# A change to a kernel

A Trainium2 kernel in Tile. Each change is traced through the code before it is run; then its result is given, and at the end why.

## The inputs

From the reference program:

~~~python
D_MODEL = 2048
BATCH = 1
SEQ = 256
DEPTH = 1
EPS = 1e-6
ROPE_THETA = 500000.0
HEAD_DIM = 128
ROPE_DIM = HEAD_DIM // 4
GDN_HEADS = 8
GDN_DK = HEAD_DIM
GDN_DV = HEAD_DIM
GDN_CONV = 4
GDN_CHUNK = 64
NSA_HEADS = 16
NSA_GROUPS = 2
NSA_HPG = NSA_HEADS // NSA_GROUPS
NSA_DK = HEAD_DIM
CMP_LEN = 32
CMP_STRIDE = 16
CMP_HIDDEN = 256
SLC_LEN = 64
SLC_TOPK = 16
WIN = 512
NSA_QBLOCK = 64
PEER_HEADS = 8
PEER_NKEYS = 128
PEER_EXPERTS = PEER_NKEYS * PEER_NKEYS
PEER_QDIM = 256
PEER_TOPK = 16
PEER_TOKBLOCK = 128
GDN_QK_W = GDN_HEADS * GDN_DK
GDN_V_W = GDN_HEADS * GDN_DV
NSA_Q_W = NSA_HEADS * NSA_DK
NSA_KV_W = NSA_GROUPS * NSA_DK
IN_WIDTHS = (GDN_QK_W, GDN_QK_W, GDN_V_W, GDN_V_W, GDN_HEADS, GDN_HEADS,
             NSA_Q_W, NSA_KV_W, NSA_KV_W, NSA_KV_W, NSA_KV_W, NSA_KV_W, NSA_KV_W, 3 * NSA_HEADS,
             D_MODEL, D_MODEL)
D_IN = 2 * GDN_QK_W + 2 * GDN_V_W + 2 * GDN_HEADS + NSA_Q_W + 6 * NSA_KV_W + 3 * NSA_HEADS + 2 * D_MODEL
NEG = -1e30
~~~

The reference program's inputs, by name, type and shape:

~~~text
x: float32 [1, 256, 2048]
c: float32 [1, 2048]
positions: int32 [1, 256]
ada_w: float32 [1, 2048, 12288]
ada_b: float32 [1, 12288]
norm1_w: float32 [1, 2048]
norm2_w: float32 [1, 2048]
w_in: float32 [1, 2048, 11840]
gdn_conv_w: float32 [1, 4, 3072]
gdn_A_log: float32 [1, 8]
gdn_dt_bias: float32 [1, 8]
gdn_norm_w: float32 [1, 128]
cmp_pos_k: float32 [1, 32, 128]
cmp_w1_k: float32 [1, 4096, 256]
cmp_w2_k: float32 [1, 256, 128]
cmp_pos_v: float32 [1, 32, 128]
cmp_w1_v: float32 [1, 4096, 256]
cmp_w2_v: float32 [1, 256, 128]
w_branch_gdn: float32 [1, 1024, 2048]
w_branch_nsa: float32 [1, 2048, 2048]
w_out: float32 [1, 2048, 2048]
peer_wq: float32 [1, 2048, 2048]
peer_keys1: float32 [1, 8, 128, 128]
peer_keys2: float32 [1, 8, 128, 128]
peer_u: float32 [1, 16384, 2048]
peer_v: float32 [1, 16384, 2048]
final_norm_w: float32 [2048]
~~~

## The kernel

This version passes the check below. Parts that the changes do not touch are left out, as marked.

~~~python
from contextlib import ExitStack
import numpy as np
import concourse.bass as bass
from concourse import mybir
F32 = mybir.dt.float32
F32R = mybir.dt.float32r
BF = mybir.dt.bfloat16
I32 = mybir.dt.int32
U32 = mybir.dt.uint32
AF = mybir.ActivationFunctionType
OP = mybir.AluOpType
AX = mybir.AxisListType
PSUM = bass.MemoryType.PSUM
DRAM = bass.MemoryType.DRAM
T = 256
D = 2048
KT = 16
EPS = 1e-6
NEG = -1e30
NHG = 8
NHN = 16
SCALE = 128 ** -0.5
_OFF = {}
# ... lines 24 to 29 left out
def _cols(n, a, w):
    return list(range(_OFF[n] + a, _OFF[n] + a + w))
# ... lines 32 to 44 left out
CHUNKS = _chunks()
WIN_AT = {}
# ... lines 47 to 50 left out
_CONSTS = {}
# ... lines 52 to 54 left out
    same = ch[:, None] == ch[None, :]
    parts = []
    def add(name, a):
        a = np.asarray(a, np.float32).reshape(128, -1)
        _CONSTS[name] = (sum(p.shape[1] for p in parts), a.shape[1])
        parts.append(a)
# ... lines 61 to 86 left out
CONSTS = _const_array()
def _ktiled(w, width):
    K, N = w.shape
    return w.reshape(K // 256, 2, 128, N // width, width).transpose(3, 0, 2, 1, 4).reshape(-1)
# ... lines 91 to 129 left out
def flat(ap, off, *dims):
    return bass.AP(tensor=ap.tensor, offset=ap.offset + off, ap=[list(x) for x in dims])
FLY = 4
NMIX = 2
AHEAD = 2
NMORE = 6
PACE = 4.5
PACE2 = 3.3
G2PACE = 4.4
RPACE = 2.0
NSPL = 5
NRAW = 4
LAG = 0.5
NLAST = 4
LANES = 4
PAIR = 2
NO1 = 4
TKT = 2
GEND = 20.0
NPAIR = 3
ZPACE = 5.0
NGT = 3
NSET = 2
WO = [(512 * j, 512) for j in range(4)]
SLICES = [(0, 1), (1, 1)] + [(2 * i, 2) for i in range(1, 8)]
PART = "ma0 mb0 ma1 mb1 ma2".split()
ORDER = "vcvs h1 h2 h3 h4 h5 h6 h7 ma0 mb0 kskw vw ma1 mb2 mb1 ma2".split()
CMP_AT = "h2 h3 h4 h5 h6 h7 kskw vw".split()
COVER_N = [["ma3"], ["mb3", "wg0"], ["wg1", "wg2"], ["wg3"]]
class Stop(Exception):
    pass
class Times:
    TABLES = {AF.Silu: 1, AF.Sigmoid: 2, AF.Exp: 3, AF.Sqrt: 4, AF.Ln: 5, AF.Sin: 6, AF.Gelu_apprx_tanh: 7}
    def __init__(self):
        self.free = dict.fromkeys([*"PVSGQD", "DQ"], 0.0)
        self.by, self.ready, self.used = {}, {}, {}
        self.slots, self.array = {}, []
        self.mark, self.table = 0.0, 0
    def tile(self, key, bufs, t):
        old = self.slots.setdefault(key, [])
        n = t.tensor.name
        self.ready[n] = self.used[n] = self.used.get(old[-bufs], 0.0) if len(old) >= bufs else 0.0
        old.append(n)
    def cost(self, e, op, out, ins, kw):
# ... lines 174 to 188 left out
        if e == "G":
            return 0.1 + n * (0.0016 if op == "scalar_tensor_tensor" else 0.0025)
        more = sum(isinstance(kw.get(k), bass.AP) for k in ("bias", "scale", "accum_out"))
        return (0.05 if self.psum(ins[0]) else 0.093) + 0.093 * more + n / 1200
    def beside(self, lhsT, out):
        r, c = lhsT.start_partition(), out.start_partition()
        new = r, r + lhsT.partition_size(), c, c + out.partition_size()
        if self.array and all(new[1] <= o[0] or o[1] <= new[0] or new[3] <= o[2] or o[3] <= new[2] for o in self.array):
            self.array.append(new)
            return True
        self.array = [new]
        return False
    def psum(self, ap):
        return ap.tensor.name.startswith("ps_")
    def note(self, e, op, args, kw):
        aps = [a for a in list(args) + [v for k, v in kw.items() if k != "accum_out"] if isinstance(a, bass.AP)]
        outs, ins = aps[:1], aps[1:]
        if kw.get("accum_out") is not None:
            outs.append(kw["accum_out"])
        start = self.free[e]
        for a in ins:
# ... lines 210 to 234 left out
    def __init__(self, engine, e, times):
        self.engine, self.e, self.times = engine, e, times
    def __getattr__(self, op):
        f = getattr(self.engine, op)
        def g(*args, **kw):
            r = f(*args, **kw)
            self.times.note(self.e, op, args, kw)
            return r
        return g
class TimedPool:
    def __init__(self, pool, name, bufs, times):
        self.pool, self.name, self.bufs, self.times = pool, name, bufs, times
    def tile(self, shape, dtype, name, tag=None, bufs=None):
        kw = {}
        if tag is not None:
            kw["tag"] = tag
        if bufs is not None:
            kw["bufs"] = bufs
        t = self.pool.tile(shape, dtype, name=name, **kw)
        self.times.tile((self.name, tag or name), bufs or self.bufs, t)
        return t
class Background:
    def __init__(self, times, cap, fill, pace):
        self.times, self.cap, self.queue, self.active = times, cap, [], []
        self.fill, self.pace, self.next_fill = fill, pace, 0.0
    def now(self):
        return self.times.free["P"]
    def add(self, gen):
        self.queue.append(gen)
# ... lines 264 to 278 left out
    def until(self, test):
        n = 0
        while not test():
            n += 1
            assert n < 20000 and (self.queue or self.active)
            self.step()
            if not test():
                t = min((task[1] for task in self.active), default=0.0)
                self.times.free["P"] = max(t, self.now() + 0.1)
    def drain(self):
        self.until(lambda: not (self.queue or self.active))
class Tokens:
    def __init__(self, n):
        self.n = n
    def take(self, k=1):
        while self.n < k:
            yield
        self.n -= k
    def give(self, k=1):
        self.n += k
class Lanes:
    def __init__(self, n):
        self.free = list(range(n))
    def take(self):
        while not self.free:
            yield
        return self.free.pop(0)
    def give(self, i):
        self.free.append(i)
def build(nc, tc, A, out, dump=None, stop=None):
    dump = dump or (lambda n, a: None)
    def at(name):
        if stop == name:
            raise Stop()
# ... lines 313 to 321 left out
def _build(nc, tc, A, out, stacks, dump, at, stop_at):
    times = Times()
    V, S, G, PE, SP = (Timed(e, n, times) for e, n in (
        (nc.vector, "V"), (nc.scalar, "S"), (nc.gpsimd, "G"), (nc.tensor, "P"), (nc.sync, "Q")))
    def stack():
        stacks.append(ExitStack())
        return stacks[-1]
    def pool(st, name, bufs=1, space=None, side=None):
        kw = {}
        if space is not None:
            kw["space"] = space
        if side is not None:
            kw["side"] = side
        return TimedPool(st.enter_context(tc.tile_pool(name=name, bufs=bufs, reuse_waits="tile", **kw)), name, bufs, times)
    LEFT, RIGHT = "left", "right"
    top = stack()
    cst = pool(top, "cst", side=LEFT)
    pss = pool(top, "pss", 8, PSUM)
    dram = pool(top, "dram", 1, DRAM)
    def ps():
        return pss.tile([128, 512], F32, name="ps")
    def act(out, in_, func, bias=0.0, scale=1.0, **kw):
        return S.activation(out, in_, func, bias=bias, scale=scale, **kw)
    def acc2():
        bg.until(lambda: banks.n > 1)
        banks.n -= 2
        return [ps(), ps()]
    bg = Background(times, 9, lambda: "first" in done and next(ada_gen, None), lambda: PACE2 if "o7" in done else PACE)
    done = set()
    banks = Tokens(6)
    def wait_for(what):
        while what not in done:
            yield
    def need(*what):
        bg.until(lambda: all(w in done for w in what))
    class Stream:
        def __init__(self, jobs, nraw, nsplit, more=None, nmore=0, until=0):
            self.st = stack()
            self.raws = pool(self.st, "raws", nraw, side=LEFT)
            self.his = pool(self.st, "his", nsplit, side=LEFT)
            self.los = pool(self.st, "los", nsplit, side=LEFT)
            self.jobs, self.nraw, self.nsplit = jobs, nraw, nsplit
            self.pieces = [(i, hf) for i, j in enumerate(jobs) for hf in range(j[3] or 1)]
            self.raw, self.where, self.ready = [], [], []
            self.got = 0
            self.room, self.open_raw = [(self.raws, nraw), (more, nmore)], [0, 0]
            self.until = until
            self.open_cut = 0
            self.held = False
            self.hold = False
        def load(self):
            while len(self.raw) < len(self.jobs):
                early = len(self.raw) < self.until
                which = [i for i in ((1, 0) if early else (0,)) if self.open_raw[i] < self.room[i][1]]
                if not which:
                    break
                src, off, n, _, *stride = self.jobs[len(self.raw)]
                r = self.room[which[0]][0].tile([128, 1024], F32, name="raw", bufs=self.room[which[0]][1])
                SP.dma_start(r[:, :n], flat(src, off, (stride[0] if stride else n, 128), (1, n)))
                self.raw.append(r)
                self.where.append(which[0])
                self.open_raw[which[0]] += 1
        def advance(self, busy):
            self.load()
            while len(self.ready) < len(self.pieces):
# ... lines 387 to 397 left out
                h = self.his.tile([128, 512], F32R, name="whi")
                l = self.los.tile([128, 512], F32R, name="wlo")
# ... lines 400 to 406 left out
        def get(self):
            if self.held:
                self.open_raw[self.where[self.pieces[self.got - 1][0]]] -= 1
            self.advance(0)
            t = self.ready[self.got]
            self.held = t[1] is None
            if not self.held:
                self.open_cut -= 1
            self.got += 1
            self.advance(0 if self.held else 1)
            return t
        def close(self):
            assert self.got == len(self.pieces)
            self.st.close()
    csp = {}
    c_all, c_com = CONSTS.shape[1], _CONSTS["ones"][0]
    cs = cst.tile([128, KT], F32, name="cs")
    SP.dma_start(cs, A["cT"])
    adabT = cst.tile([128, 96], F32, name="adabT")
    ccom = cst.tile([128, c_com], F32, name="ccom")
    def C(name):
        o, w = _CONSTS[name]
        return ccom[:, o:o + w] if o < c_com else cfr[:, o - c_com:o - c_com + w]
    ident = C("ident")
    epst = cst.tile([128, 1], F32, name="epst")
    V.memset(epst, EPS)
    mcol = cst.tile([128, 6, KT], F32, name="mcol")
    modr = dram.tile([2, D], F32, name="modr")
    x1d = dram.tile([2, 128, D], F32, name="x1d")
    crowd = dram.tile([1, D], F32, name="crowd")
    gated = [dram.tile([128, 128, 128], F32, name=f"gated{tb}") for tb in range(2)]
    def zero_task():
        zero = per.tile([128, 512], F32, name="zero")
        V.memset(zero, 0.0)
        for js in range(0, 128, 4):
            for g in gated:
                S.dma_start(g[:, js:js + 4].rearrange("i j t -> i (j t)"), zero)
                yield bg.now() + ZPACE
    def jobs_w(src, off, w, kps):
        return [(src, off + kp * 256 * w, 2 * w, 2) for kp in kps]
    def jobs_win(n, kps=range(8)):
        off, w = WIN_AT[n]
        return jobs_w(A["w_in"], off, w, kps)
    def jobs_ks(n, ks):
        off, w = WIN_AT[n]
        return [(A["w_in"], off + ks[0] // 2 * 256 * w + ks[0] % 2 * w, len(ks) * w, len(ks), 2 * w)]
    def jobs_ada(sl):
        k0, n = SLICES[sl]
        return [(A["ada_w"], (part * 16 + k0) * D * 128 + i * 128 * 1024, 1024, 0)
                for part in (SH1, SC1) for i in range(2 * n)]
    SH1, SC1, G1, SH2, SC2, G2 = range(6)
    cmp_left = [(A["cw1"], i * 128 * 1024, 1024, 0) for i in range(16)]
    LEAVE = SLICES[-1][0] // 2
# ... lines 460 to 483 left out
    def jobs_mixed(n, js):
        for kp, j in enumerate(js):
            jobs.append(j)
            if n in CMP_AT and kp % CMP_EVERY == CMP_EVERY - 1 and cmp_left:
                side.add((n, kp + (LEAVE if n in PART else 0)))
                jobs.append(cmp_left.pop(0))
    CMP_EVERY = 4
    def jobs_of(n):
        if n[:2] == "wg":
            return jobs_w(A["wg"], int(n[2]) * 1024 * 512, 512, range(4))
        return jobs_win(n, range(LEAVE, 8) if n in PART else range(8))
# ... lines 495 to 504 left out
    st_h = stack()
    hp = pool(st_h, "hp", 8, side=RIGHT)
    st_m = stack()
    stream = Stream(jobs, NRAW, NSPL, pool(st_m, "more", side=RIGHT), NMORE, n_first)
    st_a = stack()
    sbp = pool(st_a, "adasb", side=LEFT)
    n2T = sbp.tile([128, KT], F32, name="n2T")
    crow = sbp.tile([128, D], F32, name="crow")
    st_f = stack()
    cfp = pool(st_f, "cfr", side=LEFT)
    cfr = cfp.tile([128, c_all - c_com], F32, name="cfr")
    n1T = cfp.tile([128, KT], F32, name="n1T")
    G.dma_start(ccom, A["consts"][:, :c_com])
    per = pool(st_f, "per", side=LEFT)
    act(cs, cs, AF.Silu)
    def lhs(tiles):
        return lambda k, tb: tiles[k // 4][:, k % 4, tb * 128:(tb + 1) * 128]
    def dense(accs, lhi, llo, w, ks, first, last, name=None, ready=None):
        for k in ks:
# ... lines 524 to 535 left out
    def dense_all(n, lhi, llo, nk, w=512, ready=None):
        a = acc2()
        dense(a, lhi, llo, w, range(nk), 0, nk - 1, n, ready)
        return a
    def ada_tile(p, i, n, r):
        for kk in range(8 // n):
            k = i * (8 // n) + kk
            g = k % 4
            PE.matmul(p[32 * g:32 * g + 32, :128 * n], csb[:, k, :], r[:, kk * 128 * n:(kk + 1) * 128 * n],
                      start=k < 4, stop=k > 11, tile_position=(0, 32 * g))
    def ada_sum(p, n):
        sb = sbp.tile([128, 512], F32, name="adas", bufs=2)
        S.copy(sb[:, :128 * n], p[:, :128 * n])
        return sb
    def ada_cols(sb, at, k0, n):
        pc = ps()
        for db in range(n):
            PE.matmul(pc[:, db:db + 1], sb[:, db * 128:(db + 1) * 128], C("sel"), start=True, stop=True)
        ks = slice(k0, k0 + n)
        V.tensor_tensor(mcol[:, at, ks], pc[:, :n], adabT[:, at * 16 + k0:at * 16 + k0 + n], OP.add)
        if at == SC1:
            V.scalar_tensor_tensor(mcol[:, at, ks], mcol[:, at, ks], 1.0, n1T[:, ks], op0=OP.add, op1=OP.mult)
    def c_row(dst):
        for k4 in range(4):
            p = ps()
            for k in range(4):
                PE.matmul(p[:, k * 128:(k + 1) * 128], cs[:, 4 * k4 + k:4 * k4 + k + 1].to_broadcast([128, 128]), ident,
                          start=True, stop=True)
            V.tensor_copy(dst[:, k4 * 512:(k4 + 1) * 512], p)
    def ada_late(parts, crow, acol, row, room):
        raws = []
        n = 64 * len(parts)
        def load():
            m = len(raws)
            r = room(m)
            SP.dma_start(r, flat(A["ada_t"], (64 * (parts[m // 64] - 2) + m % 64) * 128 * 512, (512, 128), (1, 512)))
            raws.append(r)
        for _ in range(2):
            load()
        yield
        for i, part in enumerate(parts):
            for m in range(64):
                r = raws[64 * i + m]
                q = m % 4
                V.scalar_tensor_tensor(r, r, 1.0, crow(q), op0=OP.mult, op1=OP.mult,
                                       accum_out=acol[:, m // 4, q:q + 1])
                if len(raws) < n:
                    load()
                yield
            col = mcol[:, part, :]
            V.tensor_reduce(col, acol, axis=AX.X, op=OP.add)
            V.tensor_tensor(col, col, adabT[:, 16 * part:16 * part + 16], OP.add)
            if part == SC2:
                V.scalar_tensor_tensor(col, col, 1.0, n2T, op0=OP.add, op1=OP.mult)
            if part in (G1, G2):
                yield bg.now() + 4.0
                p = ps()
                PE.transpose(p[:16, 0:128], col, ident)
                S.copy(row, p[:16, 0:128])
                G.dma_start(flat(modr, D if part == G2 else 0, (128, 16), (1, 128)), row)
            done.add(part)
            yield
    ada_gen = ada_late((G1, SH2, SC2), lambda q: crow[:, 512 * q:512 * q + 512], sbp.tile([128, 16, 4], F32, name="acol"),
                       sbp.tile([16, 128], F32, name="adarow"),
                       lambda m: sbp.tile([128, 512], F32, name="adas", bufs=2))
    def ada_until(*parts):
        def test():
            return all(part in done for part in parts)
        while not test():
            next(ada_gen, None)
            bg.step()
            times.free["P"] += 0.5
    st_x = stack()
    px = pool(st_x, "px", side=RIGHT)
    csb = px.tile([128, KT, 32], F32, name="csb")
    xnT = px.tile([128, KT, T], F32, name="xnT")
    x_ts = []
    for tb in range(2):
        x_t = px.tile([128, D], F32, name="big", bufs=4)
        SP.dma_start(x_t, A["x"][tb])
# ... lines 616 to 619 left out
    V.tensor_copy(csb, cs[:, :, None].to_broadcast([128, KT, 32]))
    c_row(crow)
    sq = px.tile([128, D], F32, name="big", bufs=4)
    def x_norm(tb):
        x_t = x_ts[tb]
        ss = px.tile([128, 2], F32, name="ss", bufs=2)
        act(sq, x_t, AF.Square, accum_out=ss[:, 0:1])
        act(ss[:, 1:2], ss[:, 0:1], AF.Sqrt, bias=epst, scale=1.0 / D)
        V.reciprocal(ss[:, 1:2], ss[:, 1:2])
        V.tensor_scalar(x_t, x_t, ss[:, 1:2], None, op0=OP.mult)
    def x_turn(tb):
        x_t = x_ts[tb]
        for k4 in range(4):
            p = ps()
            for k in range(4):
                PE.transpose(p[:, k * 128:(k + 1) * 128], x_t[:, (4 * k4 + k) * 128:(4 * k4 + k + 1) * 128], ident)
            V.tensor_copy(xnT[:, 4 * k4:4 * k4 + 4, tb * 128:(tb + 1) * 128],
                          p.rearrange("p (k t) -> p k t", k=4))
    hhi, hlo = [], []
    c0, h0 = acc2(), acc2()
    def h_slice(k0, n):
        for k in range(k0, k0 + n):
            if k % 4 == 0:
                hhi.append(hp.tile([128, 4, T], F32R, name="ht"))
                hlo.append(hp.tile([128, 4, T], F32R, name="ht"))
            hi, lo = hhi[-1][:, k % 4, :], hlo[-1][:, k % 4, :]
            h32 = px.tile([128, T], F32, name="h32", bufs=2)
# ... lines 647 to 652 left out
    def ada_front(sl):
# ... lines 654 to 666 left out
        yield
    stream.hold = True
    for tb in range(2):
        x_norm(tb)
# ... lines 671 to 675 left out
    pts = [px.tile([128, 2, 2, 512], F32, name="big", bufs=4) for _ in range((len(PART) + 1) // 2)]
    pt = {n: pts[i // 2][:, i % 2] for i, n in enumerate(PART)}
    partd = dram.tile([len(PART), 128, 2, 512], F32, name="partd")
# ... lines 679 to 701 left out
    done.add("first")
    G.dma_start(crowd, crow[0:1, :])
    def oT(t):
        return lambda k, tb: t[:, k, tb * 128:(tb + 1) * 128]
    def proj(n):
        return dense_all(n, lhs(hhi), lhs(hlo), KT, WIN_AT[n][1])
    st_o = stack()
    oaT = pool(st_o, "oaT", side=RIGHT)
    oah = oaT.tile([128, NHG, T], F32R, name="oah")
    oal = oaT.tile([128, NHG, T], F32R, name="oal")
    rp = pool(st_f, "rp", side=LEFT)
    st_g = stack()
    pg = pool(st_g, "pg", side=RIGHT)
    sig = per.tile([128, 2, 64], F32, name="sig")
    gates = per.tile([128, 2, NHN, 3], F32, name="gates")
    gnw = per.tile([128, 1], F32, name="gnw")
    convw = per.tile([128, 3, 8, 4], F32, name="convw")
    rc = per.tile([128, 2, 32], F32, name="rc")
    rs = per.tile([128, 2, 32], F32, name="rs")
    gg = per.tile([128, 2, 8], F32, name="gg")
    Gc = per.tile([128, 2, 8], F32, name="Gc")
    nGc = per.tile([128, 2, 8], F32, name="nGc")
    gam = per.tile([128, 2, 8], F32, name="gam")
    bgm = per.tile([128, 2, 8], F32, name="bgm")
    ekd = per.tile([128, 2, 8], F32, name="ekd")
    ekn = per.tile([128, 2, 2, 8], F32, name="ekn")
    ge = per.tile([128, 4, 8], F32, name="ge")
    kcT = per.tile([128, 2, 2, T], F32, name="kcT")
    beta = sig[:, :, 8:16]
    E = pg.tile([128, 8, 2, 64], F32, name="E")
    halves = (slice(0, 64), slice(64, 128))
    def pre_task():
# ... lines 734 to 737 left out
        posi = per.tile([128, 2], I32, name="posi")
        posf = per.tile([128, 2], F32, name="posf")
        dtb = per.tile([128, 8], F32, name="dtb")
        alog = per.tile([128, 8], F32, name="alog")
# ... lines 742 to 755 left out
        TWO_PI = 6.283185307179586
# ... lines 757 to 762 left out
        V.tensor_scalar(rn, rn, 12582912.0, None, op0=OP.add)
        V.tensor_scalar(rn, rn, 12582912.0, None, op0=OP.subtract)
# ... lines 765 to 776 left out
        xa = per.tile([128, 2, 8], F32, name="xa")
        e = per.tile([128, 2, 8], F32, name="e")
        u1 = per.tile([128, 2, 8], F32, name="u1")
        cc = per.tile([128, 2, 8], F32, name="cc")
        lnu = per.tile([128, 2, 8], F32, name="lnu")
# ... lines 782 to 785 left out
        V.tensor_scalar(u1, e, 1.0, None, op0=OP.add)
        act(lnu, u1, AF.Ln)
        yield
        V.tensor_scalar(cc, u1, 1.0, None, op0=OP.subtract)
# ... lines 790 to 793 left out
        V.tensor_scalar(xa, xa, 0.0, None, op0=OP.max)
# ... lines 795 to 798 left out
        for tb in range(2):
            PE.matmul(p[:, 8 * tb:8 * tb + 8], C("tri"), gg[:, tb, :], start=True, stop=True)
            PE.matmul(p[:, 16 + 8 * tb:24 + 8 * tb], C("same"), gg[:, tb, :], start=True, stop=True)
            for hf in range(2):
                o = 32 + 8 * (2 * tb + hf)
                PE.matmul(p[:, o:o + 8], C(f"ind{hf}"), gg[:, tb, :], start=True, stop=True)
        V.tensor_copy(Gc, p[:, 0:16].rearrange("p (b h) -> p b h", b=2))
        V.tensor_scalar(nGc, Gc, -1.0, None, op0=OP.mult)
# ... lines 807 to 813 left out
        for h0 in (0, 4):
# ... lines 815 to 817 left out
            for h in range(4):
                for tb in range(2):
                    for r in halves:
                        PE.matmul(pe[r, h, tb], gg[:, tb, h0 + h:h0 + h + 1].to_broadcast([128, 64]), C("tri")[:, r],
                                  start=True, stop=True)
            yield
            for h in range(h0, h0 + 4):
# ... lines 825 to 829 left out
    def rope(dst, src, tb, n):
        t1 = rp.tile([128, n, 32], F32, name="rt1", bufs=2)
        b = lambda a, s: a[:, tb, None, s].to_broadcast([128, n, 16])
        lo, hi = slice(0, 16), slice(16, 32)
        V.tensor_tensor(t1[:, :, lo], src[:, :, hi], b(rs, lo), OP.mult)
        V.tensor_tensor(t1[:, :, hi], src[:, :, lo], b(rs, hi), OP.mult)
        V.tensor_tensor(dst[:, :, 0:32], src[:, :, 0:32], rc[:, tb, None, :].to_broadcast([128, n, 32]), OP.mult)
        V.tensor_tensor(dst[:, :, 0:32], dst[:, :, 0:32], t1, OP.add)
    def transpose_to(p, src, n):
        for i in range(n):
            PE.transpose(p[:, i * 128:(i + 1) * 128], src[:, i, :], ident)
        return p[:, :n * 128].rearrange("p (n t) -> p n t", n=n)
    def kv_rot(a, o, dst, free):
        rts = []
        for tb in range(2):
            r = rp.tile([128, 2, 128], F32, name="kv_t", bufs=3)
            S.copy(r, a[tb][:, o:o + 256].rearrange("p (g d) -> p g d", g=2))
            rts.append(r)
        banks.give(free)
        yield from wait_for("rope")
        yield
        for tb in range(2):
            rope(rts[tb], rts[tb], tb, 2)
        yield
        yield from banks.take()
        p = ps()
        for tb in range(2):
            transpose_to(p[:, tb * 256:(tb + 1) * 256], rts[tb], 2)
        yield
        V.tensor_copy(dst.rearrange("p g (b t) -> p b g t", b=2), p.rearrange("p (b g t) -> p b g t", b=2, g=2))
        banks.give()
    tk_in, tk_nz, tk_cv, tk_o1, tk_end = Tokens(2), Tokens(FLY + 1), Tokens(2), Tokens(NO1), Tokens(1)
    solving = {}
    gsq = pg.tile([128, 128], F32, name="gsq")
    Em = pg.tile([128, 2, 64], F32, name="Em")
    inclTd = C("inclTd").rearrange("p (c j) -> p c j", c=2)
    Yd = [pg.tile([128, 2, 128], F32, name=f"Yd{i}") for i in range(LANES)]
    def chunkwise(out, lhsT, rhs):
        for r in halves:
            PE.matmul(out[r], lhsT[r], rhs[r], start=True, stop=True)
    def gdn_head(h, a):
        yield from tk_in.take()
        yield from tk_nz.take()
        qkv = pg.tile([128, 2, 384], F32, name="qkv", bufs=2)
        nz = pg.tile([128, 2, 128], F32, name="nz", bufs=FLY + 1)
# ... lines 875 to 883 left out
        cv = pg.tile([128, 3, T], F32, name="cv", bufs=FLY)
        for i in range(3):
            p = ps()
            for tb in range(2):
                PE.transpose(p[:, tb * 128:(tb + 1) * 128], qkv[:, tb, i * 128:(i + 1) * 128], ident)
            act(cv[:, i, :], p[:, :T], AF.Copy, scale=convw[:, i, h, 3:4])
            for j in range(3):
                s = 3 - j
# ... lines 892 to 905 left out
        sc = pg.tile([128, 6, 2], F32, name="gsc", bufs=FLY)
        for w in range(2):
            for tb in range(2):
                act(gsq, pqk[:, tb, w], AF.Square, accum_out=sc[:, w, tb:tb + 1])
        act(sc[:, 0:2, :], sc[:, 0:2, :], AF.Sqrt, bias=epst)
        yield
# ... lines 912 to 922 left out
        kb = pg.tile([128, 2, 128], F32, name="kb", bufs=FLY)
        vb = pg.tile([128, 2, 128], F32, name="vb", bufs=FLY)
        kd = pg.tile([128, 3, 128], F32, name="kd", bufs=FLY)
        for tb in range(2):
            act(kb[:, tb, :], pqk[:, tb, 1], AF.Copy, scale=sc[:, 5, tb:tb + 1])
            for hf in range(2 - tb):
                act(kd[:, 2 * tb + hf, :], pqk[:, tb, 1], AF.Copy, scale=ekn[:, tb, hf, h:h + 1])
            act(vb[:, tb, :], pv[:, tb], AF.Copy, scale=sc[:, 3, tb:tb + 1])
        banks.give()
        tk_cv.give()
# ... lines 933 to 936 left out
        QKm = pg.tile([128, 2, 2, 64], F32, name="QKm", bufs=FLY)
# ... lines 938 to 948 left out
        WT, U = kb, vb
# ... lines 950 to 952 left out
        o1 = pg.tile([128, 2, 128], F32, name="o1", bufs=NO1)
# ... lines 954 to 956 left out
        for n in range(4):
            tb, hf = n // 2, n % 2
            r = slice(64 * hf, 64 * hf + 64)
            if n:
                p = ps()
                PE.matmul(p[:, 0:128], WT[:, tb, :], st, start=True, stop=True)
                PE.matmul(p[:, 128:256], cv[:, 0, 128 * tb:128 * tb + 128], st, start=True, stop=True)
                V.tensor_tensor(U[r, tb, :], U[r, tb, :], p[r, 0:128], OP.subtract)
                act(o1[r, tb, :], p[r, 128:256], AF.Copy, scale=gam[r, tb, h:h + 1])
                yield
            if n < 3:
                p = ps()
                PE.matmul(p[:, 0:128], kd[:, n, :], U[:, tb, :], start=True, stop=True)
                new = kd[:, n, :]
                if n:
# ... lines 972 to 975 left out
            if hf:
                PE.matmul(pov[:, tb], QKm[:, tb].rearrange("p c i -> p (c i)"), U[:, tb, :], start=True, stop=True)
            yield
        yield from tk_end.take()
        so = pg.tile([128, 4], F32, name="so", bufs=3)
# ... lines 981 to 983 left out
        o2 = pg.tile([128, 2, 128], F32, name="o2", bufs=1)
        for tb in range(2):
            act(o2[:, tb, :], o1[:, tb, :], AF.Square, scale=sc[:, 0, tb:tb + 1], accum_out=so[:, tb:tb + 1])
        act(so[:, 2:4], so[:, 0:2], AF.Sqrt, bias=epst, scale=1.0 / 128)
        yield
# ... lines 989 to 997 left out
        pv = transpose_to(p, o2, 2).rearrange("p b t -> p (b t)")
        act(oah[:, h, :], pv, AF.Copy, scale=gnw)
        V.scalar_tensor_tensor(oal[:, h, :], pv, gnw, oah[:, h, :], op0=OP.mult, op1=OP.subtract)
        tk_end.give()
        done.add(f"o{h}")
    def solve(h, lane, cv, sc, kb, vb, QKm):
        p2 = ps()
        pqk = p2[:, 0:256].rearrange("p (b a t) -> p b a t", b=2, a=2)
        for tb in range(2):
            for r in halves:
                ts_ = slice(tb * 128 + r.start, tb * 128 + r.stop)
                PE.matmul(pqk[r, tb], cv[:, 1, ts_], cv[:, 0:2, ts_], start=True, stop=True)
        L = pg.tile([128, 2, 64], F32, name=f"L{lane}")
        for tb in range(2):
# ... lines 1012 to 1017 left out
        def level(l):
            Cl = pg.tile([128, 2, 64], F32, name=f"Cl{lane}")
            V.tensor_tensor(Cl, L, C(f"lev{l}")[:, None, :].to_broadcast([128, 2, 64]), OP.mult)
            return Cl
        Cl = level(0)
        yield
        XY = pg.tile([128, 2, 2, 64], F32, name=f"XY{lane}")
# ... lines 1025 to 1033 left out
        for l in range(1, 6):
# ... lines 1035 to 1038 left out
            N1 = pg.tile([128, 2, 64], F32, name=f"N1{lane}")
# ... lines 1040 to 1051 left out
            else:
                Y = Yd[lane]
# ... lines 1054 to 1058 left out
        for tb in range(2):
            PE.matmul(pw[:, 0, tb], kb[:, tb, :], Y[:, tb], start=True, stop=True)
            PE.matmul(pw[:, 1, tb], Y[:, tb], vb[:, tb, :], start=True, stop=True)
        S.copy(kb, pw[:, 0])
        V.tensor_copy(vb, pw[:, 1])
        yield
    bg.add(pre_task())
    bg.add(zero_task())
    def kc_task():
        yield from kv_rot(c0, 64, kcT[:, 0], 1)
        done.add("kc")
    bg.add(kc_task())
    bg.add(gdn_head(0, h0))
    kT = per.tile([128, 2, 2, T], F32, name="kT")
    vsw = per.tile([128, 2, 2, 2, 128], F32, name="vsw")
    def vcvs_task(a):
        vt = []
        for tb in range(2):
            r = rp.tile([128, 2, 128], F32, name="kv_t", bufs=3)
            S.copy(r, a[tb][:, 0:256].rearrange("p (g d) -> p g d", g=2))
            V.tensor_copy(vsw[:, tb, 0], a[tb][:, 256:512].rearrange("p (g d) -> p g d", g=2))
            vt.append(r)
        banks.give(2)
        yield
        p = ps()
        for tb in range(2):
            transpose_to(p[:, tb * 256:(tb + 1) * 256], vt[tb], 2)
        S.copy(kcT[:, 1].rearrange("p g (b t) -> p b g t", b=2), p.rearrange("p (b g t) -> p b g t", b=2, g=2))
        yield from wait_for("kc")
        yield
        windows(0)
        yield
        windows(1)
        done.add("vc")
    def kskw_task(a):
        for w in range(2):
            yield from kv_rot(a, 256 * w, kT[:, :, w, :], 2 * w)
        done.add("k")
    def vw_task(a):
        for tb in range(2):
            V.tensor_copy(vsw[:, tb, 1], a[tb][:, 0:256].rearrange("p (g d) -> p g d", g=2))
        banks.give(2)
        done.add("vw")
        yield
    mixd = dram.tile([8, 128, 2, 512], F32, name="mixd")
    tk_mix = Tokens(NMIX)
    def cover(n):
        bg.until(lambda: tk_mix.n > 0)
        tk_mix.n -= 1
        t = per.tile([128, 2, 512], F32, name="mix", bufs=NMIX)
        at = mixd[2 * int(n[2]) + (n[1] == "b")]
# ... lines 1110 to 1132 left out
    kcm = per.tile([128, 2, 16], F32, name="kcm")
    vcm = per.tile([128, 2, 128], F32, name="vcm")
    G.memset(vcm, 0.0)
    st_b = stack()
    pb = pool(st_b, "pb", side=RIGHT)
    cpos = pb.tile([128, 2, 32], F32, name="cpos")
    cw2 = pb.tile([128, 2, 2, 128], F32, name="cw2")
    G.dma_start(cpos, A["cposT"].rearrange("p (a l) -> p a l", a=2))
    G.dma_start(cw2, A["cw2"].rearrange("p (a b d) -> p a b d", a=2, b=2))
    blocks = [pb.tile([128, 4, 2, 16], F32, name=f"blocks{i}") for i in range(3)]
    for b in blocks:
        G.memset(b[:, :, :, 15], 0.0)
    def windows(i):
        lq, w = i // 2, i % 2
        for g in range(2):
            s = kcT[:, w, g, :]
            win = bass.AP(tensor=s.tensor, offset=s.offset + 4 * lq, ap=[list(s.ap[0]), [1, 4], [16, 15]])
            V.tensor_tensor(blocks[i % 3][:, :, g, 0:15], win,
                            cpos[:, w, 4 * lq:4 * lq + 4, None].to_broadcast([128, 4, 15]), OP.add)
    def cmp_task():
        need("vc")
        bg.until(lambda: banks.n > 0)
        banks.n -= 1
        p = ps()
# ... lines 1157 to 1166 left out
        hs = pb.tile([128, 512], F32, name="hs")
# ... lines 1168 to 1171 left out
    def cmp_end(hs):
        yield times.ready[hs.tensor.name] + LAG
        p = ps()
        for hb in range(2):
            for w in range(2):
                o, a = 64 * hb + 32 * w, 256 * w + 128 * hb
                PE.matmul(p[:, o:o + 32], hs[:, a:a + 128], C("selc"), start=True, stop=True)
        ht = pb.tile([128, 2, 2, 2, 16], F32, name="ht_c")
        act(ht, p[:, 0:128].rearrange("p (b w g n) -> p b w g n", b=2, w=2, g=2), AF.Gelu_apprx_tanh)
# ... lines 1181 to 1207 left out
    dump("vsw", vsw)
    obT = pool(st_o, "obT", side=RIGHT)
    obh = obT.tile([128, NHN, T], F32R, name="obh")
    obl = obT.tile([128, NHN, T], F32R, name="obl")
    st_n = stack()
    pn = pool(st_n, "pn", side=RIGHT)
    identb = per.tile([128, 128], BF, name="identb")
    causb = per.tile([128, 128], BF, name="causb")
    cmpmb = per.tile([128, 2, 16], BF, name="cmpmb")
# ... lines 1217 to 1220 left out
    def q_task(j, a):
        qs = []
        for tb in range(2):
            r = pn.tile([128, 4, 128], F32, name="qs", bufs=2)
            av = a[tb].rearrange("p (h d) -> p h d", h=4)
            act(r, av, AF.Copy, scale=SCALE)
            qs.append(r)
        banks.give(2)
# ... lines 1229 to 1231 left out
        qT = pn.tile([128, 4, T], F32, name="qT", bufs=2)
# ... lines 1233 to 1242 left out
    PTcs = [pn.tile([128, T], F32, name=f"PTc{i}") for i in range(3)]
    for t in PTcs:
        G.memset(t, 0.0)
    def head_task(h, q):
# ... lines 1247 to 1253 left out
        mb = causb[:, None, :].to_broadcast([128, 2, 128])
        PE.matmul(a0, q0, kT[:, g, :, 0:128], start=True, stop=False)
        PE.matmul(a0, identb, mb, start=False, stop=True)
        cc = pA[:, 256:288].rearrange("p (b n) -> p b n", b=2)[:, :, 0:15]
        for tb in range(2):
            PE.matmul(cc[:, tb], q[:, tb * 128:(tb + 1) * 128], kcm[:, g, 0:15], start=tb == 0, stop=False)
        PE.matmul(cc, identb, cmpmb[:, :, 0:15], start=False, stop=True)
        PE.matmul(b1, q1, kT[:, g], start=True, stop=False)
        PE.matmul(b1[:, :, 128:256], identb, mb, start=False, stop=True)
        yield
        mx = pn.tile([128, 2, 3], F32, name="mx", bufs=4)
        sm = pn.tile([128, 2, 3], F32, name="sm", bufs=4)
        V.tensor_reduce(mx[:, 0, 1:3], a0, axis=AX.X, op=OP.max, negate=True)
        V.tensor_reduce(mx[:, :, 0], cc, axis=AX.X, op=OP.max, negate=True)
        V.tensor_reduce(mx[:, 1, 1:3], b1, axis=AX.X, op=OP.max, negate=True)
        yield
        P0 = pn.tile([128, 2, 128], F32, name="P0", tag="P0", bufs=4)
        P1 = pn.tile([128, 2, 256], F32, name="P1", bufs=4)
        Pc = pn.tile([128, 2, 16], F32, name="Pc", bufs=4)
        for w in range(2):
            act(P0[:, w, :], a0[:, w, :], AF.Exp, bias=mx[:, 0, 1 + w:2 + w], accum_out=sm[:, 0, 1 + w:2 + w])
        for tb in range(2):
            act(Pc[:, tb, 0:15], cc[:, tb, :], AF.Exp, bias=mx[:, tb, 0:1], accum_out=sm[:, tb, 0:1])
        for w in range(2):
            act(P1[:, w, :], b1[:, w, :], AF.Exp, bias=mx[:, 1, 1 + w:2 + w], accum_out=sm[:, 1, 1 + w:2 + w])
        banks.give(2)
        yield
# ... lines 1281 to 1293 left out
        PT0 = pn.tile([128, 2, T], F32, name="PT0", bufs=3)
        PT1 = pn.tile([128, 2, 128], F32, name="PT1", bufs=3)
# ... lines 1296 to 1309 left out
        po = p[:, 0:T]
        PE.matmul(po, vcm[:, g, :], PTc, start=True, stop=False)
        for w in range(2):
            PE.matmul(po, vsw[:, 0, w, g], PT0[:, w, :], start=False, stop=False)
# ... lines 1314 to 1319 left out
    for j in range(4):
        bg.add(q_task(j, proj(f"nq{j}") if j else nq))
        for n in COVER_N[j]:
            cover(n)
    pn0 = dense_all("wn0", oT(obh), oT(obl), 16, ready=lambda k: f"b{k}")
    bg.drain()
    dump("obh", obh)
# ... lines 1327 to 1329 left out
    st_y = stack()
    yTp = pool(st_y, "yT", side=LEFT)
    yh = yTp.tile([128, KT, T], F32R, name="yh")
    yl = yTp.tile([128, KT, T], F32R, name="yl")
    st_w = stack()
    yw = pool(st_w, "yw", side=RIGHT)
    def to_lhs(p, hi, lo):
        S.copy(hi, p)
        V.tensor_tensor(lo, p, hi, OP.subtract)
    def y_task(j, y):
        yield times.ready[y.tensor.name] + LAG
        for tb in range(2):
            pv = transpose_to(ps(), y[:, tb, :].rearrange("p (k t) -> p k t", k=4), 4)
            yield
            c = slice(tb * 128, (tb + 1) * 128)
            to_lhs(pv, yh[:, 4 * j:4 * j + 4, c], yl[:, 4 * j:4 * j + 4, c])
        done.add(f"y{j}")
    def mix_load(j):
        sa = yw.tile([128, 2, 512], F32, name="sa", bufs=2)
        sb = yw.tile([128, 2, 512], F32, name="sb", bufs=2)
        G.dma_start(sa, mixd[2 * j])
        G.dma_start(sb, mixd[2 * j + 1])
        return sa, sb
    mixes = [mix_load(0)]
    for j in range(4):
# ... lines 1355 to 1362 left out
        bg.add(y_task(j, sb))
    po0 = dense_all("wo0", oT(yh), oT(yl), 16, ready=lambda k: f"y{k // 4}")
    bg.drain()
    ada_until(G1)
# ... lines 1367 to 1371 left out
    st_1 = stack()
    xp = pool(st_1, "xp", side=RIGHT)
    x1 = xp.tile([128, 2, D], F32, name="x1")
    g1b = xp.tile([128, D], F32, name="g1b")
    G.dma_start(g1b, flat(modr, 0, (0, 128), (1, D)))
    ss1 = xp.tile([128, 2, len(WO)], F32, name="ss1")
    r1 = xp.tile([128, 2], F32, name="r1")
    dg = xp.tile([128, 2, 128], F32, name="dg")
    def x1_part(tb, j, c, a, xr):
        w = WO[j][1]
        V.tensor_tensor(x1[:, tb, c], a[:, :w], g1b[:, c], OP.mult)
        V.tensor_tensor(x1[:, tb, c], x1[:, tb, c], xr[:, tb, :w], OP.add)
        act(ps()[:, :w], x1[:, tb, c], AF.Square, accum_out=ss1[:, tb, j:j + 1])
        G.dma_start(x1d[tb, :, c], x1[:, tb, c])
    def x1_norm(tb):
        r = r1[:, tb:tb + 1]
        V.tensor_reduce(r, ss1[:, tb, :], axis=AX.X, op=OP.add)
        act(r, r, AF.Sqrt, bias=epst, scale=1.0 / D)
        V.reciprocal(r, r)
        V.tensor_scalar(dg[:, tb, :], ident, r, None, op0=OP.mult)
    def xr_load(j):
        o, w = WO[j]
        xr = xp.tile([128, 2, 512], F32, name="xr", bufs=2)
        G.dma_start(xr[:, :, :w], A["x"][:, :, o:o + w].rearrange("b p d -> p b d"))
        return xr
# ... lines 1397 to 1434 left out
    h2 = [hp.tile([128, 2, 2, T], F32R, name="ht") for _ in range(8)]
    def h2_of(k):
        return h2[k // 2][:, k % 2, 0], h2[k // 2][:, k % 2, 1], h2[k // 2][:, k % 2].rearrange("p n t -> p (n t)")
    def h2_pairs(k2s):
        new = [ps() for _ in k2s]
        for tb in range(2):
            for k2, p in zip(k2s, new):
                for i in range(2):
                    k = 2 * k2 + i
                    PE.matmul(p[:, i * 256 + tb * 128:i * 256 + tb * 128 + 128], x1[:, tb, k * 128:(k + 1) * 128],
                              dg[:, tb, :], start=True, stop=True)
        return new
    pairs = h2_pairs(range(NPAIR))
    q4 = [ps() for _ in range(4)]
    for k in range(17):
        if k == 0:
            stream.advance(0)
        if k < 16:
            pk = pairs[k // 2][:, k % 2 * 256:k % 2 * 256 + 256]
            hi, lo, _ = h2_of(k)
            h32 = xp.tile([128, T], F32, name="h32b", bufs=2)
# ... lines 1456 to 1469 left out
    st_A = stack()
    pA_ = pool(st_A, "A", 1, side=RIGHT)
    sp = pool(st_A, "sp", side=RIGHT)
    gates_of = []
    def gates_load(j):
        g = sp.tile([128, 2, 2, 128], F32, name="gates2", bufs=NGT)
        for tb in range(2):
            G.dma_start(g[:, tb], gated[tb][:, j:j + 2])
        gates_of.append(g)
    st_e = stack()
    ep = pool(st_e, "ep", side=RIGHT)
    JA = 80
    act_by = [pA_.tile([128, n, T], F32, name=f"A{i}") for i, n in enumerate((JA, 128 - JA))]
    scr = act_by[1].rearrange("p j t -> p (j t)")
    def at_j(j):
        return act_by[j >= JA][:, j - JA * (j >= JA), :]
    taken = 0
    def tmp(n, dt=F32):
        nonlocal taken
        o = taken
        taken += n
        assert taken <= (128 - JA) * T
        return (scr if dt is F32 else scr.bitcast(dt))[:, o:o + n]
# ... lines 1493 to 1507 left out
    place = ep.tile([128, 2, 128], U32, name="place")
    gate = ep.tile([128, 2, 128], F32, name="gate")
    MIN = -3.0e38
    def top16(val, idx, src, copy):
        V.max(out=val[:, 0:8], in_=src)
        V.max_index(out=idx[:, 0:8], in_max=val[:, 0:8], in_values=src)
        V.match_replace(out=copy, in_to_replace=val[:, 0:8], in_values=src, imm_value=MIN)
        V.max(out=val[:, 8:16], in_=copy)
        V.max_index(out=idx[:, 8:16], in_max=val[:, 8:16], in_values=copy)
# ... lines 1517 to 1574 left out
        V.scalar_tensor_tensor(i, i, 128.0, j, op0=OP.mult, op1=OP.add)
# ... lines 1576 to 1584 left out
    def stat512(p, h, l, k0, n):
        for k in range(n):
            kk = k0 + k
            w, wl_ = h[:, k * 128:(k + 1) * 128], l[:, k * 128:(k + 1) * 128]
            a, _, ab = h2_of(kk)
            PE.matmul(p, w, ab, start=kk == 0, stop=False)
            PE.matmul(p[:, :T], wl_, a, start=False, stop=kk == 15)
            bg.step()
    def stat256(p, h, l, k0, n):
        for k in range(n):
            kk = k0 + k
            w, wl_ = h[:, k * 128:(k + 1) * 128], l[:, k * 128:(k + 1) * 128]
            a, b, _ = h2_of(kk)
            PE.matmul(p, w, a, start=kk == 0, stop=False)
            PE.matmul(p, w, b, start=False, stop=False)
            PE.matmul(p, wl_, a, start=False, stop=kk == 15)
            bg.step()
# ... lines 1602 to 1614 left out
    for j in range(128):
# ... lines 1616 to 1628 left out
        if wide:
            t = ep.tile([128, T], F32, name="aj", bufs=2)
# ... lines 1631 to 1639 left out
    vp_ = lambda: hp.tile([128, 1024], F32, name="ht")
    for j in range(0, 2 * NGT, 2):
        gates_load(j)
    ssf = sp.tile([128, 2, 4], F32, name="ssf")
    rf = sp.tile([128, 2], F32, name="rf")
    g2b, fwb, x1l = [], [], [None, None]
    def last_load(dst, src):
        G.dma_start(dst, src)
        return dst
    def x1_load(half):
        x1l[half] = [last_load(vp_(), x1d[tb, :, 1024 * half:1024 * half + 1024]) for tb in range(2)]
    def g2_task():
        crow = [last_load(vp_(), flat(crowd, 1024 * i, (0, 128), (1, 1024))) for i in range(2)]
        room, small = vp_(), vp_()
# ... lines 1654 to 1666 left out
    def gate_mult(j):
        a = act_by[j >= JA][:, j - JA * (j >= JA):j - JA * (j >= JA) + 2, :].rearrange("p j (b t) -> p b j t", b=2)
        V.tensor_tensor(a, a, gates_of[j // 2], OP.mult)
        if j + 2 * NGT < 128:
            gates_load(j + 2 * NGT)
    def w_split(j):
        a = at_j(j)
        wh = wp.tile([128, T], F32R, name="wh", bufs=AHEAD + 1)
        wl_ = wp.tile([128, T], F32R, name="wl", bufs=AHEAD + 1)
        S.copy(wh, a)
        V.tensor_tensor(wl_, a, wh, OP.subtract)
        return wh, wl_
    def x2_square(half, tb, c, acc):
        act(acc, x1l[half][tb][:, 512 * c:512 * c + 512], AF.Square, accum_out=ssf[:, tb, 2 * half + c:2 * half + c + 1])
    def x2(half, tb, c, acc, between=lambda: None):
        cs_ = slice(512 * c, 512 * c + 512)
        x = x1l[half][tb][:, cs_]
        V.tensor_tensor(acc, acc, g2b[half][:, cs_], OP.mult)
        between()
        V.tensor_tensor(x, x, acc, OP.add)
# ... lines 1687 to 1699 left out
    def norm(tb):
        r = rf[:, tb:tb + 1]
        V.tensor_reduce(r, ssf[:, tb, :], axis=AX.X, op=OP.add)
        act(r, r, AF.Sqrt, bias=epst, scale=1.0 / D)
    def last0(tb):
        r, t = rf[:, tb:tb + 1], x1l[0][tb]
        V.reciprocal(r, r)
        act(t, t, AF.Copy, scale=r)
        SP.dma_start(out[tb, :, 0:1024], t)
    def last1(tb):
        for c in range(2):
            cs_ = slice(512 * c, 512 * c + 512)
            t = x1l[1][tb][:, cs_]
            V.scalar_tensor_tensor(t, t, rf[:, tb:tb + 1], fwb[1][:, cs_], op0=OP.mult, op1=OP.mult)
            SP.dma_start(out[tb, :, 1024 + 512 * c:1536 + 512 * c], t)
    def products(acc, w, tb, piece, first, last):
        c = slice(tb * 128, (tb + 1) * 128)
        PE.matmul(acc, w[0][:, c], piece[0], start=first, stop=False)
        PE.matmul(acc, w[0][:, c], piece[1], start=False, stop=False)
        PE.matmul(acc, w[1][:, c], piece[0], start=False, stop=last)
        bg.step()
# ... lines 1721 to 1758 left out
def kernel(**inputs):
    import concourse.bacc as bacc
    import concourse.tile as tile
    from concourse.bass_utils import run_bass_kernel_spmd
    arrays = layout({n: np.asarray(a) for n, a in inputs.items()})
    nc = bacc.Bacc("TRN2", target_bir_lowering=False, num_devices=1)
    A = {n: nc.dram_tensor(n, a.shape, mybir.dt.from_np(a.dtype), kind="ExternalInput").ap() for n, a in arrays.items()}
    out = nc.dram_tensor("out", (2, 128, D), F32, kind="ExternalOutput").ap()
    with tile.TileContext(nc) as tc:
        build(nc, tc, A, out)
    r = run_bass_kernel_spmd(nc, [arrays], core_ids=[0])
    return r.results[0]["out"].reshape(1, T, D)
~~~

## The check

Each version is built for the chip and then run in the instruction-level simulator with its race detector on. The run must end, and the outputs must be finite and agree with the reference within bounds. A version can fail by a data race, a semaphore race, a deadlock, NaN or inf, wrong values, a read of memory that it has not written, or a refusal by the build. The simulator fills memory that was never written with NaN and refuses most reads of bytes that still belong to an earlier tile. Tile gives a tile its slot at its first write; tiles of one tag take their slots in the order in which the code first writes them, while other ready work may be reordered; a deadlock over slots is found when the kernel is built.

## Change 1, to the kernel above

~~~diff
--- before.py
+++ after.py
@@ -562,7 +562,7 @@
                 PE.matmul(p[:, k * 128:(k + 1) * 128], cs[:, 4 * k4 + k:4 * k4 + k + 1].to_broadcast([128, 128]), ident,
                           start=True, stop=True)
             V.tensor_copy(dst[:, k4 * 512:(k4 + 1) * 512], p)
-    def ada_late(parts, crow, acol, row, room):
+    def ada_late(parts, crow, acol, row, room, pool=False):
         raws = []
         n = 64 * len(parts)
         def load():
@@ -577,8 +577,12 @@
             for m in range(64):
                 r = raws[64 * i + m]
                 q = m % 4
-                V.scalar_tensor_tensor(r, r, 1.0, crow(q), op0=OP.mult, op1=OP.mult,
-                                       accum_out=acol[:, m // 4, q:q + 1])
+                if pool:
+                    G.tensor_tensor(r, r, crow(q), OP.mult)
+                    act(r, r, AF.Copy, accum_out=acol[:, m // 4, q:q + 1])
+                else:
+                    V.scalar_tensor_tensor(r, r, 1.0, crow(q), op0=OP.mult, op1=OP.mult,
+                                           accum_out=acol[:, m // 4, q:q + 1])
                 if len(raws) < n:
                     load()
                 yield
@@ -597,7 +601,7 @@
             yield
     ada_gen = ada_late((G1, SH2, SC2), lambda q: crow[:, 512 * q:512 * q + 512], sbp.tile([128, 16, 4], F32, name="acol"),
                        sbp.tile([16, 128], F32, name="adarow"),
-                       lambda m: sbp.tile([128, 512], F32, name="adas", bufs=2))
+                       lambda m: sbp.tile([128, 512], F32, name="adas", bufs=2), True)
     def ada_until(*parts):
         def test():
             return all(part in done for part in parts)
@@ -842,7 +846,7 @@
     def kv_rot(a, o, dst, free):
         rts = []
         for tb in range(2):
-            r = rp.tile([128, 2, 128], F32, name="kv_t", bufs=3)
+            r = rp.tile([128, 2, 128], F32, name="kv_t", bufs=4)
             S.copy(r, a[tb][:, o:o + 256].rearrange("p (g d) -> p g d", g=2))
             rts.append(r)
         banks.give(free)
@@ -1074,7 +1078,7 @@
     def vcvs_task(a):
         vt = []
         for tb in range(2):
-            r = rp.tile([128, 2, 128], F32, name="kv_t", bufs=3)
+            r = rp.tile([128, 2, 128], F32, name="kv_t", bufs=4)
             S.copy(r, a[tb][:, 0:256].rearrange("p (g d) -> p g d", g=2))
             V.tensor_copy(vsw[:, tb, 0], a[tb][:, 256:512].rearrange("p (g d) -> p g d", g=2))
             vt.append(r)
~~~

### Trace

1. The diff, hunk by hunk.
- Hunk 1: `ada_late` gains a parameter `pool=False`.
- Hunk 2: under `pool`, the one VectorE `scalar_tensor_tensor` becomes `G.tensor_tensor(r, r, crow(q), OP.mult)` and `act(r, r, AF.Copy, accum_out=acol[:, m // 4, q:q + 1])`. It touches tag `adas` (2 slots, [128, 512] fp32), `crow`, `acol`, and the queues of GpSimd and ScalarE.
- Hunk 3: `ada_gen` passes `True`.
- Hunks 4 and 5: tag `kv_t` in pool `rp` goes from 3 to 4 slots, in `kv_rot` and `vcvs_task`.

2. Does the parameter `pool` hide the function `pool`? Inside `ada_late` tiles come from `room(m)` and `ps()`, and `pool(...)` is never called there. A second caller may sit in `g2_task`, which is left out; the default `False` gives it the old branch.

3. Are the operands legal? `r` and `crow` both come from `sbp`, which has no `space` argument, so both are SBUF. The rule that GpSimd cannot touch PSUM is not hit. Both are [128, 512] fp32 starting at partition 0: `crow[:, 512 * q:512 * q + 512]` with q = 3 ends at 2048 = D. The Trainium skill, "GPSIMD Engine Reference", measures an fp32 `tensor_tensor` on that engine, so the instruction exists there.

4. Is `AF.Copy` with `accum_out` accepted? `act` passes `bias=0.0, scale=1.0` as immediates, the form of `act(kb[:, tb, :], pqk[:, tb, 1], AF.Copy, scale=...)`. The Trainium skill, "ScalarE activation tables: per-element evaluation and per-set limits", says the accumulator output works alike whichever table is read and adds the fp32 results along the free dimension. It also notes that Copy gets its own operand handling in the compiler, without saying what that excludes. In-place use is in `act(t, t, AF.Copy, scale=r)`. The accumulator is fp32, so no low-precision accumulation arises.

5. Values by hand. m = 0: q = 0, `acol[:, 0, 0]` = sum of r × `crow[:, 0:512]`. m = 37: q = 1, `acol[:, 9, 1]`. m = 63: q = 3, `acol[:, 15, 3]`. All 64 cells are written once per part before `V.tensor_reduce(col, acol, ...)`. The old form computed (r × 1.0) × crow and summed it; the new product is the same, only the summation order may differ. Does the second part add onto the first part's cells? `act(gsq, ..., accum_out=sc[:, w, tb:tb + 1])` writes into a fresh `sc` slot that nothing cleared; adding to it would give NaN or a refused read, so `accum_out` overwrites.

6. Ordering of data. The chain for one `r` is SP DMA write, GpSimd read and write, ScalarE read and write, release. `crow` is written by `V.tensor_copy(dst[...], p)` in `c_row(crow)`, traced before `done.add("first")`, which gates the fill of `ada_gen`. `acol` is now written by ScalarE and read by VectorE; the next part's writes must follow that read. Each is a plain access on a named tile, and Tile draws the semaphores from access history. No hand-written wait is added or removed. Consecutive GpSimd instructions use different `r` slots and read nothing the previous one wrote.

7. Slots of `adas`. Two loads come first; `load()` for m + 2 is traced after the `act` on m, which is now the last user of that slot. So load m + 2 waits on SP for ACT(m), which waits for G(m), which waits for load m. All of these come earlier in trace order. `ada_sum` shares the tag; its caller `ada_front` is left out, and its name and position put it before `"first"`. The trace order of `adas` tiles is unchanged.

8. Neighbours on GpSimd and ScalarE. GpSimd also issues DMAs: `G.dma_start(crowd, ...)`, the `modr` row, `mix_load`, `g1b`. G(m) can now hold up those of them that are traced after it until load m lands on SP, and load m can stand behind a `Stream.load` DMA that waits for a `raw` slot. Is there a cycle? `Stream.load` only allocates when `self.open_raw[i] < self.room[i][1]`, so the slot's readers are already traced. The old VectorE instruction had the same dependence on SP. On ScalarE, ACT(m) waits only on G(m). The shared SBUF port between VectorE and GpSimd blocks for one instruction and costs time only.

9. The time model changes the trace. `times.note` now charges "G" 0.1 + 512 × 0.0025 = 1.38 and "S" 0.093 + 0.093 + 512 / 1200 ≈ 0.61 per step, and takes the work off "V". The argument forms match existing calls (positional `tensor_tensor`, `act` with `accum_out`). `step`, `note` and the head of `cost` are left out. If task wake-ups follow these times, the interleave of background tasks shifts. Tags with tokens (`tk_in` 2 against `qkv` bufs 2, `tk_nz` FLY + 1 against `nz`, `tk_mix` against `mix`) stay bounded. `ps()` has 8 slots against `banks = Tokens(6)`, and several `ps()` calls take no token; these rely on the interleave, which the printed lines do not settle.

10. `kv_t` has no tokens. Users: `kc_task` (2 tiles), `vcvs_task` (2), `kskw_task` (2 then 2). `kc_task` holds its two across `wait_for("rope")`. If `vcvs_task` starts in that window, four are live; with 3 slots the fourth would wait on readers traced later. Four slots cover that case. `vcvs_task` reads its two after one `yield`. `ORDER` puts `kskw` after h1 to h7, by which time `need("vc")` style waits and `"kc"` are long past, and its second `kv_rot` begins after the first has transposed. Both sites say 4, so the tag is consistent.

11. Space. One more slot is 2 × 128 × 4 = 1024 bytes per partition in `rp`, on the left side, from the opening of `rp` until `st_f` closes. The total cannot be formed because allocations are left out. Reuse of `hp` slots and `scr` shows a tight budget, yet the growth is small.

12. Weighing. No printed line gives a certain fault. Possible ones, by when they are met: a refusal at build for 1 KiB more SBUF or for Copy with `accum_out`; then a slot deadlock from a shifted interleave on untokened `ps()` tiles. None follows from the printed code. The riskiest new access is `act(r, r, AF.Copy, accum_out=acol[...])`, closed by its trace position after `G.tensor_tensor(r, ...)` and before `load()` and `V.tensor_reduce(col, acol, ...)`. The version is expected to pass.

Verdict before the run: it passes the check (chance of passing: 70 in 100).

### Result

The version passed the check. It also gave the right result on a Trainium2 chip.

## Why change 1 passed

A near version deadlocked:

~~~text
DeadlockException: Deadlock detected!
Tile kv_t_2501 (needed by I-2502, InstTensorCopy from kernel.py::240) is waiting for a slot of tag 'kv_t' (without tag= or offset=, a tile's tag is its name) of pool 'rp' (bufs=3); all of that tag's slots are held by kv_t_2248, kv_t_2250, kv_t_2498.
Tile adas_2506 (needed by I-2507, InstDMACopy from kernel.py::240) is waiting for a slot of tag 'adas' (without tag= or offset=, a tile's tag is its name) of pool 'adasb' (bufs=2); all of that tag's slots are held by adas_2392, adas_2437.
If the tiles on a line above must be live at the same time, raise bufs= for their tag or give some of them another tag.
[cut]
~~~

From that version to this one:

~~~diff
--- before.py
+++ after.py
@@ -847,5 +847,5 @@
         rts = []
         for tb in range(2):
-            r = rp.tile([128, 2, 128], F32, name="kv_t", bufs=3)
+            r = rp.tile([128, 2, 128], F32, name="kv_t", bufs=4)
             S.copy(r, a[tb][:, o:o + 256].rearrange("p (g d) -> p g d", g=2))
             rts.append(r)
@@ -1079,5 +1079,5 @@
         vt = []
         for tb in range(2):
-            r = rp.tile([128, 2, 128], F32, name="kv_t", bufs=3)
+            r = rp.tile([128, 2, 128], F32, name="kv_t", bufs=4)
             S.copy(r, a[tb][:, 0:256].rearrange("p (g d) -> p g d", g=2))
             V.tensor_copy(vsw[:, tb, 0], a[tb][:, 256:512].rearrange("p (g d) -> p g d", g=2))
~~~

The weak place is tag `kv_t` in pool `rp`, which no `Tokens` count bounds. `kc_task` writes two tiles in `kv_rot` and keeps them across `yield from wait_for("rope")`; their last reader, `transpose_to`, is traced later. `vcvs_task` writes two more before its first `yield`, so four are live when it starts in that window.

The near version had 3 slots: `kv_t_2501` waits while `kv_t_2248`, `kv_t_2250` and `kv_t_2498` hold them all. The message names no tasks. The id gaps likely do: 2 fits the loop of `kv_rot` (tile, copy), 3 fits `vcvs_task` (tile, `S.copy`, `V.tensor_copy`). So I-2502 is likely the second `S.copy` of `vcvs_task`. The wait of `adas_2506` is likely a consequence, since an `adas` slot is now freed by a ScalarE `act`. The message is cut, so the whole cycle is not shown.

The rule comes from the message: tiles of one tag that must be live together need that many slots. `bufs=4` at both sites gives 2 + 2.

The passing kernel also had `bufs=3`. It was likely protected by a different interleave, with the multiply and sum on VectorE and charged to "V"; `step` and `note`, which decide that, are left out. The old branch with 4 slots is not run.

The trace in hindsight. Step 10 decided it: "four are live", covered by four slots. It put this as a condition; the near run shows four tiles in demand.

Step 4 is false in "as immediates, the form of `act(kb...`": that call's scale is the pointer `sc[:, 5, tb:tb + 1]`. Step 8 is false in "ACT(m) waits only on G(m)": from the second part on it also follows `V.tensor_reduce(col, acol, ...)`.

Steps 7 (`ada_front`), 8 (`advance`), 9 (`n` = 512, `step`, `note`) and 10 (`kskw` timing) rested on left-out lines or a guess.

The result settles the extra 1024 bytes, Copy with `accum_out`, and the untokened `ps()` tiles for this build.

To carry over. When a change moves work between engines in a kernel whose trace order follows its own time model, count, for each pool tag without a token bound, the tiles that tasks hold across a `yield` or `wait_for`. Compare the worst overlap with `bufs`.
